# A change to a kernel

A Trainium2 kernel in raw Bass. Each change is traced through the code before it is run; then its result is given, and at the end why.

## The inputs

From the reference program:

~~~python
D_MODEL = 1024
BATCH = 1
SEQ = 1024
DEPTH = 1
HEAD_DIM = 64
Q_BLOCK = 128
EPS = 1e-6
A_HEADS = 8
A_W = A_HEADS * HEAD_DIM
B_HEADS = 8
B_W = B_HEADS * HEAD_DIM
B_Q_RANK = 256
B_KV_RANK = 128
IDX_HEADS = 8
IDX_DIM = 32
IDX_TOPK_MAX = 256
C_GROUPS = ((128, 1), (512, 4), (2048, 16))
C_HEADS_PER_GROUP = 4
C_HEADS = C_HEADS_PER_GROUP * len(C_GROUPS)
C_W = C_HEADS * HEAD_DIM
IN_WIDTHS = (A_W, A_W, A_W, A_HEADS, A_W,
             B_Q_RANK, B_KV_RANK, IDX_DIM, IDX_HEADS, B_W,
             C_W, C_W, C_W, C_W,
             D_MODEL, D_MODEL, D_MODEL)
D_IN = sum(IN_WIDTHS)
kernel_name = "hybrid_fox_dsa_dilated_gated"
F32 = jnp.float32
_drawn_inputs = setup_inputs
def setup_inputs(seed: int = 0) -> dict:
    key = jax.random.key(seed)
    ks = jax.random.split(key, 16)
    nrm = lambda k, shape, fan_in: jax.random.normal(k, shape, F32) * (fan_in ** -0.5)
    return {
        "x": jax.random.normal(ks[0], (BATCH, SEQ, D_MODEL), F32),
        "norm_g": 1.0 + 0.05 * jax.random.normal(ks[1], (DEPTH, D_MODEL), F32),
        "w_in": nrm(ks[2], (DEPTH, D_MODEL, D_IN), D_MODEL),
        "b_forget": 1.0 + 0.5 * jax.random.normal(ks[3], (DEPTH, A_HEADS), F32),
        "g_cq": 1.0 + 0.05 * jax.random.normal(ks[4], (DEPTH, B_Q_RANK), F32),
        "w_uq": nrm(ks[5], (DEPTH, B_Q_RANK, B_W), B_Q_RANK),
        "w_uq_idx": nrm(ks[6], (DEPTH, B_Q_RANK, IDX_HEADS * IDX_DIM), B_Q_RANK),
        "g_ckv": 1.0 + 0.05 * jax.random.normal(ks[7], (DEPTH, B_KV_RANK), F32),
        "w_ukv": nrm(ks[8], (DEPTH, B_KV_RANK, 2 * HEAD_DIM), B_KV_RANK),
        "w_a": nrm(ks[9], (DEPTH, A_W, D_MODEL), A_W),
        "w_b": nrm(ks[10], (DEPTH, B_W, D_MODEL), B_W),
        "w_c": nrm(ks[11], (DEPTH, C_W, D_MODEL), C_W),
        "w_o": nrm(ks[12], (DEPTH, D_MODEL, D_MODEL), D_MODEL),
        "final_g": 1.0 + 0.05 * jax.random.normal(ks[13], (D_MODEL,), F32),
    }
def setup_inputs(seed=0):
    import zlib
    import numpy as np
    out = dict(_drawn_inputs(seed))
    spreads = {}
    factors = {'g_ckv': 6.884}
    for name, (base, spread) in spreads.items():
        noise = np.random.default_rng([zlib.crc32(name.encode()), seed]).standard_normal(out[name].shape)
        drawn = base * np.exp(spread * noise) if base else spread * noise
        out[name] = __import__('jax').numpy.asarray(drawn.astype(out[name].dtype))
    for name, factor in factors.items():
        out[name] = (out[name] * factor).astype(out[name].dtype)
    return out
~~~

## The kernel

This version passes the check below. Parts that the changes do not touch are left out, as marked.

~~~python
from contextlib import ExitStack
import numpy as np
import concourse.bass as bass
from concourse import mybir
P = 128
D = 1024
T = 1024
KC = D // P
TB = T // P
HALF = 512
HD = 64
A_HEADS, B_HEADS, C_HEADS, IDX_HEADS = 8, 8, 12, 8
IDX_DIM = 32
TOPK = 256
PICKS = 6
BY_ACT = (4, 5)
EPS = 1e-6
SCALE = HD ** -0.5
C_GROUPS = ((128, 1), (512, 4), (2048, 16))
NEG = -1e30
CAUSAL = -1e38
WIDTHS = (("qa", 512), ("ka", 512), ("va", 512), ("fa", 8), ("za", 512), ("cq", 256), ("ckv", 128), ("kidx", 32),
          ("widx", 8), ("zb", 512), ("qc", 768), ("kc", 768), ("vc", 768), ("zc", 768), ("ga", D), ("gb", D), ("gc", D))
COL, at = {}, 0
# ... lines 25 to 29 left out
ALU = mybir.AluOpType
ACTF = mybir.ActivationFunctionType
RAW = 3
SPL = 3
EARLY = 1
RATE_B = 0.84
PTS = 4
RELUS = 3
IDX_BLOCKS = ((7,), (6,), (5,), (4,), (3, 2))
LOW = 32
ROWS = P
PW = 432
NCH = {"a": 4, "b": 4, "c": 6}
def c_slope(h):
    return float(np.float32(2.0 ** (-8.0 * (h + 1) / C_HEADS)))
def build_plan():
    plan, uses, blocks = [], [0] * 4, []
    count = {"ring": 0, "tp": 0, "hs": 0, "S": 0, "L": 0, "unit": 0, "z": 0, "zt": 0, "qk": 0}
    tiles, unit_of_tp, units_seen, last_split = {}, [], [], {}
    def use(b):
        uses[b] += 1
        return b, uses[b] - 1
    def ring():
        count["ring"] += 1
        return use(2 + count["ring"] % 2)
    def nxt(name, n=1):
        count[name] += n
        return count[name] - n
    def step(kind, **kw):
        plan.append((kind, kw))
        return kw
    later, defer = [], [False]
    def flush_later():
        while later:
            later.pop(0)()
    soon = []
    def flush_soon():
        while soon:
            soon.pop(0)()
    def split(br, c):
        for t in range(2):
            z = step("z_split", c=c, th=t, zn=count["z"] - 2 + t, hs=nxt("hs"), br=br)
            last_split[br, t] = z["hs"]
    def multiply(br, c, th):
        share = ring()
        step("share", br=br, c=c, th=th, u=share)
        step("z_product", br=br, c=c, th=th, zn=nxt("z"), share=share, held=last_split.get((br, th)))
    def shared(br, c):
        for th in range(2):
            share = ring()
            step("share", br=br, c=c, th=th, u=share)
            step("z_shared", br=br, c=c, th=th, zn=nxt("z"), share=share, held=last_split.get((br, th)))
        split(br, c)
    def tile_pieces(kind, c, src, chunks=KC, parts=1, **kw):
        u = [use(0), use(1)]
        tiles[kind, c] = u
# ... lines 86 to 117 left out
    def tile(*args, **kw):
        for _ in tile_pieces(*args, **kw):
            pass
    fill, owed = [], [0.0]
    def pump(pieces):
        waiting = len(soon)
        owed[0] += pieces
        while owed[0] >= 1 and fill:
            owed[0] -= 1
            flush_later()
            try:
                next(fill[0])
            except StopIteration:
                fill.pop(0)
                owed[0] += 1
                continue
            while waiting and soon:
                waiting -= 1
                soon.pop(0)()
        while waiting and soon:
            waiting -= 1
            soon.pop(0)()
        if not fill:
            owed[0] = 0.0
    def flush():
        while fill:
            pump(1)
        flush_later()
        flush_soon()
    picking = [("bit", n) for n in range(32)] + [("bound", 0), ("above", 0), ("above", 1), ("count", 0), ("equal", 0), ("equal", 1)]
    picking += [(kind, i) for i in range(2, TB) for kind in ("ties", "mask")]
    def pick():
        if picking:
            kind, n = picking.pop(0)
            step(kind, n=n)
# ... lines 153 to 158 left out
            def logits():
                x = units[s]
                x["slots"] = 2 if x["W"] > HALF else 1
                x.update(S=nxt("S", x["slots"]), L=nxt("L", 2), unit=nxt("unit"))
                units_seen.append(x)
                plan.append(("logits", x))
            def turn(x, groups):
                for g in x["groups"][groups]:
                    g.update(use=ring(), tp=nxt("tp"))
                    unit_of_tp.append(x)
                step("turn", unit=x, groups=groups)
# ... lines 170 to 209 left out
    def attend(br, after):
        units, before = [], {}
        for ch in range(NCH[br]):
            def next_fill(ch=ch):
                if br != "c" or ch:
                    flush()
                    fill.extend(qkv(br, ch + 1) if ch + 1 < NCH[br] else after())
            def v_turns(ch=ch):
                for half in range(2):
                    tiles["V" + br, ch, half] = ring()
                    step("v_turn", br=br, ch=ch, half=half, use=tiles["V" + br, ch, half])
            at = len(units)
            before.setdefault(at, []).append(next_fill)
            if br == "c" and ch == 0:
                before.setdefault(2, []).append(lambda: step("gates"))
                before.setdefault(4, []).append(lambda: step("gate_sums", u=[ring(), ring()]))
                before.setdefault(6, []).append(lambda: step("gate_split"))
            before.setdefault(at + 1, []).append(v_turns)
            if br == "a":
                for i in range(4):
                    def bcast(h=2 * ch + i % 2, th=i // 2):
                        tiles["negc", h, th] = ring()
                        step("c_bcast", h=h, th=th, u=tiles["negc", h, th])
                    before.setdefault(at - 5 + i if ch else (0, 0, 2, 3)[i], []).append(bcast)
            for b in range(TB):
                W = {0: P * min(b + 1, 2), 1: P * (b % 2 + 1), 2: P}[ch // 2] if br == "c" else P * (b + 1)
                units.append(dict(br=br, ch=ch, b=b, W=W))
        pair_run(units, before, 0.8)
    def qkv(br, ch, parts=1):
        return [tile_pieces(w + br, ch, "h", parts=parts) for w in "qkv"]
    def share_turns(br):
        for half in range(2):
            step("share_turn", br=br, half=half, use=ring(), hs=nxt("hs"))
# ... lines 243 to 262 left out
    def x_pair(first, kp):
        step("x_turn", parts=[(2 * kp, first, 2), (2 * kp + 1, first, 2)], use=use(kp), hs=nxt("hs"))
    def x_turns(chunks):
        for kc in chunks:
            step("x_turn", parts=[(kc, TB // 2, 4)], use=use(kc % 4), hs=nxt("hs"))
    def turn_back(half, parts, free=None):
        for i, part in enumerate(parts):
            a = step("back", half=half, part=part, use=use(i % 4) if free else ring())
            if part < 3:
                a["hs"] = nxt("hs")
    def tokens(tb, chunks=range(KC)):
        step("tokens", tb=tb, chunks=chunks)
# ... lines 275 to 310 left out
    def project(kind, c, th):
        if kind == "b_q":
            step(kind, c=c, th=th, u=ring())
        else:
            step(kind, c=c, th=th, u=ring(), hs=nxt("hs"))
            low[kind, c] = count["hs"]
    pump(2)
    for th in range(2):
# ... lines 319 to 326 left out
        def end():
            if h in (1, 2):
                project("i_q", 1, h - 1)
            pump(1)
# ... lines 331 to 340 left out
        for half in range(2):
# ... lines 342 to 348 left out
    defer[0] = False
    step("phase", name="c_merge")
    flush_later()
    while fill:
        pump(1)
        a = next(a for kind, a in reversed(plan) if kind == "block")
        b = blocks[a["n"]]
        if a["th"] == 0 and (b["kind"] == "gc" or b["base"] == 0 and (b["kind"] == "wc" or b["c"] in (2, 4))):
            pick()
    flush()
    assert not picking
# ... lines 360 to 374 left out
    for half in range(2):
# ... lines 376 to 379 left out
def hybrid_layer_kernel(nc, x, norm_g, w_in, b_forget, g_cq, w_uq, w_uq_idx, g_ckv, w_ukv, w_a, w_b, w_c, w_o, final_g,
                        out):
    plan, blocks, info = build_plan()
    tiles, units = info["tiles"], info["units"]
    with ExitStack() as ctx:
        def sb(name, shape, dt=F32, es=ctx):
            return es.enter_context(nc.sbuf_tensor(name, shape, dt))
        def psum(name, cols):
            return ctx.enter_context(nc.psum_tensor(name, [P, cols], F32))
        def sem(name):
            return ctx.enter_context(nc.semaphore(name))
        hs = sb("hs", [P, 2, KC, T], F32R)
        w_raw = sb("w_raw", [P, RAW, 4, P])
        w_hl = sb("w_hl", [P, SPL, 2, 4, P], F32R)
        score = sb("score", [P, P * TB * (TB + 1) // 2])
        rowsT = sb("rowsT", [ROWS, T], F32R)
        sel = sb("sel", [ROWS, A_HEADS, HD], F32R)
        ident = sb("ident", [P, P])
        tri_b = sb("tri_b", [P, P], BF16)
# ... lines 399 to 411 left out
        def at(kib, name, shape, dt=F32):
            with ExitStack() as es:
                if kib:
                    sb(name + "_below", [P, int(kib * 256)], F32, es)
                return sb(name, shape, dt, es)
# ... lines 417 to 426 left out
        f_raw, f_cum = at(92, "f_raw", [A_HEADS, T]), at(88, "f_cum", [A_HEADS, T])
# ... lines 428 to 432 left out
        Y = {"c": at(0, "yc", [P, 6, T]), "a": at(0, "ya", [P, 4, T]), "b": at(64, "yb", [P, 4, T])}
        Q = {"c": [at(k, f"qc{k}", [P, T]) for k in (24, 36)],
             "a": [at(k, f"qa{k}", [P, 2, T], F32R) for k in (80, 16)]}
        K = {"c": [at(k, f"kc{k}", [P, T]) for k in (28, 40)],
             "a": [at(k, f"ka{k}", [P, 2, T], F32R) for k in (88, 56)]}
        V = {"c": [at(k, f"vc{k}", [P, TB, P]) for k in (32, 44)], "a": [at(k, f"va{k}", [P, TB, P]) for k in (68, 24)],
             "b": at(96, "vb", [P, TB, HD])}
        VT = {"c": at(48, "vtc", [P, T]), "a": at(72, "vta", [P, T])}
        PR = {"c": at(52, "pc", [P, 2, 2 * P]), "a": at(28, "pa", [P, 2, T]), "b": at(32, "pb", [P, 2, T])}
        PT = {"c": at(54, "ptc", [P, 4, 4, P]), "a": at(36, "pta", [P, 4, 4, P]), "b": at(40, "ptb", [P, 4, 4, P])}
        idle_out, ties = at(96, "idle_out", [P, T], BF16), at(96, "ties", [P, T], F16)
        idle_out8, state = at(71, "idle_out8", [P, 6 * P], U8), at(71.75, "state", [P, 10, PICKS], I32)
        bits, cand, keep, pos, val, thr, over, above, carry, need = (state[:, i, :] for i in range(10))
        pos, val, thr, over, need = (t.bitcast(F32) for t in (pos, val, thr, over, need))
        bmc = at(62, "bmc", [P, 2, 2 * P])
        negc = [at(k, f"negc{k}", [P, T]) for k in (44, 48, 52, 64)]
        khb, qb, srow = at(80, "khb", [P, 2, T], F32R), at(88, "qb", [P, 2, 2, HALF], F32R), at(76, "srow", [P, T])
        statT, natS = at(24, "statT", [8, 3, T]), at(36, "natS", [P, TB, 3, 2, 4])
        eS, wS, shareN = at(37, "eS", [P, 3, TB, 4]), at(38, "wS", [P, 3, TB, 4]), at(39, "shareN", [P, TB, 3, 4])
        mxS = at(40, "mxS", [P, TB, 4])
        shareC, selC = at(64, "shareC", [ROWS, T], F32R), at(68, "selC", [ROWS, C_HEADS, HD], F32R)
        YH = {"c": at(0, "ych", [P, 6, T], F32R), "a": at(0, "yah", [P, 4, T], F32R), "b": at(64, "ybh", [P, 4, T], F32R)}
        YL = {"c": at(24, "ycl", [P, 6, T], F32R), "a": at(16, "yal", [P, 4, T], F32R), "b": at(0, "ybl", [P, 4, T], F32R)}
# ... lines 456 to 462 left out
        bank = [psum(f"bank{i}", HALF) for i in range(4)]
# ... lines 464 to 466 left out
        qb_dram = nc.dram_tensor("qb_scratch", [B_HEADS // 2, P, T], F32, kind="Internal").ap()
        kb_dram = nc.dram_tensor("kb_scratch", [P, 2, T], F32R, kind="Internal").ap()
        vb_dram = nc.dram_tensor("vb_scratch", [P, TB, HD], F32, kind="Internal").ap()
        m_dram = nc.dram_tensor("merged_scratch", [KC, P, T], F32, kind="Internal").ap()
        consts_in, fg_in, xo_in = sem("consts_in"), sem("fg_in"), sem("xo_in")
        x_in = [sem(f"x_in{i}") for i in range(TB)]
        m_stored, m_loaded = [sem(f"m_stored{i}") for i in range(2)], [sem(f"m_loaded{i}") for i in range(2)]
# ... lines 474 to 476 left out
        bank_full = [sem(f"bank_full{i}") for i in range(4)]
        bank_free = [sem(f"bank_free{i}") for i in range(4)]
        slot_full, slot_free, logit_ready = sem("slot_full"), sem("slot_free"), sem("logit_ready")
# ... lines 480 to 486 left out
        forget_sum, forget_log, gates_ready, bias_in = (sem(n) for n in
            ("forget_sum", "forget_log", "gates_ready", "bias_in"))
        cum_ready, kidx_high, kidx_low = sem("cum_ready"), sem("kidx_high"), sem("kidx_low")
        rows_zero, cum_high, cum_low = sem("rows_zero"), sem("cum_high"), sem("cum_low")
        qk_high = sem("qk_high")
        kv_spilled, q_spilled = sem("kv_spilled"), sem("q_spilled")
        relu_used, score_done = sem("relu_used"), sem("score_done")
        cand_ready, act_counted = sem("cand_ready"), sem("act_counted")
        bias_ready, sel_ready = sem("bias_ready"), sem("sel_ready")
# ... lines 496 to 504 left out
        ended = {e: sem(f"ended_{e}") for e in ("pe", "act", "dve", "pool")}
        def full(eng, u):
            eng.wait_ge(bank_full[u[0]], u[1] + 1)
        def freed(eng, u):
            eng.wait_ge(bank_free[u[0]], u[1] + 1)
        def claim(pe, u):
            if u[1]:
                pe.wait_ge(bank_free[u[0]], u[1])
        def phase_end(eng, name, k):
            if name == "pool":
                eng.sem_inc(ended[name], 1)
            else:
                eng.drain().then_inc(ended[name], 1)
            if name != "pe":
                for other in ended:
                    if other != name:
                        eng.wait_ge(ended[other], k)
        def block_done(eng, n):
            if blocks[n]["last"]:
                full(eng, blocks[n]["done"])
            else:
                eng.wait_ge(w_used, sum(not b["last"] for b in blocks[:n + 1]))
# ... lines 527 to 530 left out
            def cols(w, col, width=P):
                return w[rows, col:col + width].rearrange("(k p) c -> p k c", p=P)
# ... lines 533 to 540 left out
        def v_tokens(br, ch, t, b):
            g = ch // 2 if br == "c" else 0
            if g == 1:
                return t.rearrange("q (x r) -> q r x", r=4)[:, b // 2, (b % 2) * P:(b % 2 + 1) * P]
            return t[:, b * P:(b + 1) * P]
        def score_of(i):
            o = P * i * (i + 1) // 2
            return score[:, o:o + P * (i + 1)]
        def wo_of(half, cc):
            return wo_hl[half][:, (cc + KC // 2) % KC]
        def gate_of(br, c, th):
            if br == "b" and c == KC - 1:
                return last_gate[:, th * HALF:(th + 1) * HALF]
            return tm[:, 2 * (c % 2) + th, :]
        def logit_bias(u, hh):
            if u["br"] == "a":
                return negc[(2 * u["ch"] + hh) % 4][:, 0:u["W"]]
            if u["br"] == "b":
                return score_of(u["b"])
            return bmc[:, hh, 0:P] if u["ch"] // 2 == 2 else bmc[:, hh, 2 * P - u["W"]:2 * P]
        def stats_of(u, hh):
            if u["br"] == "c":
                h4 = 2 * (u["ch"] % 2) + hh
                return stat[:, u["ch"] // 2, u["b"], 0, h4:h4 + 1], stat[:, u["ch"] // 2, u["b"], 1, h4:h4 + 1]
            k, h = (u["L"] + hh) % 8, 2 * u["ch"] + hh
            return nmax[:, k:k + 1], den[:, u["b"], h:h + 1]
        def slot_of(u, hh):
            if u["slots"] == 2:
                return u["S"] + hh, slot[(u["S"] + hh) % 2][:, 0:u["W"]]
            return u["S"], slot[u["S"] % 2][:, hh * HALF:hh * HALF + u["W"]]
        def last_slot(u):
            return u["S"] + u["slots"] - 1
        steps = {}
        for kind, a in plan:
# ... lines 575 to 578 left out
        last_S, last_pv, last_logit = {}, {}, {}
        for u in units:
            last_S[u["br"], u["ch"]] = last_slot(u)
            last_pv[u["br"], u["ch"]] = u["pv"]
            last_logit[u["br"], u["ch"]] = u["L"] + 1
        units_c = [u for u in units if u["br"] == "c"]
        stat_uses = [a["use"] for a in steps["stat_turn"]]
        share_uses = {br: [a["use"] for a in steps["share_turn"] if a["br"] == br] for br in "cab"}
        shares = {"c": shareC, "a": rowsT, "b": rowsT}
        def turned_room(eng, grp):
            if grp["tp"] >= PTS:
                full(eng, info["unit_of_tp"][grp["tp"] - PTS]["pv"])
        def stat_rows(a):
            g, half = a["g"], a["half"]
            y, src = statT[:, g, :], bank[a["use"][0]][0:8, :]
            if g == 0:
                y = y[:, half * HALF:(half + 1) * HALF]
            elif g == 1:
                y = y.rearrange("q (x r) -> q r x", r=4)[:, 2 * half:2 * half + 2, :]
                src = src.rearrange("q (r x) -> q r x", r=2)
            else:
                y = y.rearrange("q (u c) -> q c u", c=16)[:, 8 * half:8 * half + 8, :]
                src = src.rearrange("q (c u) -> q c u", c=8)
            return y, src
# ... lines 603 to 636 left out
        def _(pool):
            g = nc.gpsimd
            chain = [0]
            def then(ins):
                chain[0] += 1
                ins.then_inc(pool_consts, 1)
                pool.wait_ge(pool_consts, chain[0])
# ... lines 644 to 663 left out
            def load_first_sums(branches):
                for c in range(2):
                    pool.wait_ge(m_stored[c], 16 * (KC // 2) * branches)
                    pool.dma_start(ms[:, c, :], m_dram[c]).then_inc(m_loaded[c], 16)
            def load_q(ch, half):
                src = qb_dram[ch][:, half * HALF:(half + 1) * HALF]
                pool.dma_start(qb[:, half, 1, :].bitcast(F32), src).then_inc(qb_in[half], 16)
            k = 0
            for kind, a in plan:
# ... lines 673 to 698 left out
                elif kind == "nat_split":
                    j = a["part"]
                    if j % 2:
                        kk = slice(2 * j, 2 * j + 2)
                        pool.wait_ge(nat_high, j + 1)
                        g.tensor_tensor(pw_hl[:, kk, 1, :], pw_raw[:, kk, :], pw_hl[:, kk, 0, :].bitcast(F32),
                                        ALU.subtract).then_inc(nat_low[1], 1)
                elif kind == "pw_split":
                    pool.wait_ge(pw_high, 1)
                    g.tensor_tensor(ix_hl[:, 1], ix_raw[:], ix_hl[:, 0].bitcast(F32), ALU.subtract).then_inc(pw_low, 1)
                    g.tensor_tensor(uq_hl[:, 1], uq_raw[:], uq_hl[:, 0].bitcast(F32), ALU.subtract).then_inc(pw_low, 1)
                    for r, s in ((0, 0), (1, 0), (2, 1)):
                        ins = g.tensor_tensor(ukv_hl[:, 1, r, :], ukv_raw[:, s, :], ukv_hl[:, 0, r, :].bitcast(F32),
# ... lines 712 to 719 left out
                elif kind == "b_q" and a["th"]:
                    freed(pool, a["u"])
                    pool.dma_start(qb_dram[a["c"]], bq_raw[:]).then_inc(q_spilled, 16)
                elif kind == "i_stage":
                    pool.wait_ge(low_ready, a["low"])
                    if a["h"] >= 2:
                        pool.wait_ge(slot_full, len(IDX_BLOCKS) * (a["h"] - 1))
# ... lines 727 to 755 left out
        def _(pe):
            def split_product(out_, wh, wl, mh, ml, start, stop):
                pe.matmul(out_, wh, mh, start=start, stop=False)
                pe.matmul(out_, wh, ml, start=False, stop=False)
                return pe.matmul(out_, wl, mh, start=False, stop=stop)
            k = 0
            for kind, a in plan:
# ... lines 763 to 853 left out
                elif kind == "i_dots":
# ... lines 855 to 862 left out
                    for i in a["rows"]:
                        W = (i + 1) * P
# ... lines 865 to 870 left out
                elif kind == "v_turn":
# ... lines 872 to 875 left out
                    for j in range(4):
                        ins = pe.transpose(bank[a["use"][0]][:, j * P:(j + 1) * P],
                                           v_tokens(br, a["ch"], VT[br][:], 4 * a["half"] + j), ident[:])
                    ins.then_inc(bank_full[a["use"][0]], 1)
                elif kind == "c_bcast":
                    pe.wait_ge(cum_low, 1)
                    pe.wait_ge(sel_ready, 1)
                    u, th = a["u"], a["th"]
                    claim(pe, u)
                    pe.matmul(bank[u[0]][:], sel[:, a["h"], 0:1].to_broadcast([ROWS, P]), rowsT[:, th * HALF:(th + 1) * HALF],
                              start=True, stop=True).then_inc(bank_full[u[0]], 1)
                elif kind == "logits":
                    br, W = a["br"], a["W"]
                    if br != "b" and a["b"] == 0:
                        for w in "qk":
                            for u in tiles[w + br, a["ch"]]:
# ... lines 892 to 1016 left out
        def _(act):
            A = nc.scalar.activation
            chain = [0]
            done = [0]
            def then(ins):
                chain[0] += 1
                ins.then_inc(act_chain, 1)
                act.wait_ge(act_chain, chain[0])
# ... lines 1025 to 1038 left out
            def split_nat(j):
                kk = slice(2 * j, 2 * j + 2)
                act.wait_ge(nat_in[j], 48)
                A(pw_hl[:, kk, 0, :], pw_raw[:, kk, :], ACTF.Copy).then_inc(nat_high, 1)
            k = counted = 0
            for kind, a in plan:
# ... lines 1045 to 1052 left out
                    def root(i):
                        act.wait_ge(var_ready, i + 1)
                        A(rstd[:, 1, i:i + 1], rstd[:, 0, i:i + 1], ACTF.Sqrt).then_inc(root_ready, 1)
# ... lines 1056 to 1087 left out
                elif kind == "back":
# ... lines 1089 to 1091 left out
                    if part < 3:
                        dst = ckv_hl[:, 0, ts] if part == 2 else cq_hl[:, 0, part, ts]
                        A(dst, bank[u[0]][:], ACTF.Copy, scale=gq[:, part:part + 1]).then_inc(high_ready, 1)
                    else:
                        A(kidx_hl[:, ts], bank[u[0]][:], ACTF.Copy).then_inc(kidx_high, 1)
                elif kind == "pw_split":
                    act.wait_ge(tok_full, TB)
# ... lines 1099 to 1109 left out
                elif kind == "gate_sums":
                    for half, u in enumerate(a["u"]):
                        full(act, u)
                        A(f_raw[:, half * HALF:(half + 1) * HALF], bank[u[0]][0:A_HEADS, :],
                          ACTF.Copy).then_inc(bank_free[u[0]], 1)
                elif kind == "gate_split":
                    act.wait_ge(cum_ready, 1)
                    act.wait_ge(rows_zero, 1)
                    A(rowsT[0:A_HEADS, :], f_cum[:], ACTF.Copy).then_inc(cum_high, 1)
                elif kind == "b_k":
                    for th, u in enumerate(a["u"]):
                        full(act, u)
                        A(iq_hl[1][:, 0, th * HALF:(th + 1) * HALF], bank[u[0]][:], ACTF.Copy).then_inc(high_ready, 1)
                elif kind == "b_v":
                    u = a["u"][0]
                    full(act, u)
                    A(v_st[:].rearrange("p b d -> p (b d)"), bank[u[0]][:], ACTF.Copy).then_inc(bank_free[u[0]], 1)
                elif kind == "q_split":
                    ch, half = a["ch"], a["half"]
                    act.wait_ge(qb_in[half], 16 * (ch + 1))
                    A(qb[:, half, 0, :], qb[:, half, 1, :].bitcast(F32), ACTF.Copy).then_inc(q_high, 1)
                elif kind in ("b_q", "i_q"):
                    c, th, u = a["c"], a["th"], a["u"]
# ... lines 1133 to 1142 left out
                    full(act, u)
                    A(dst[:, th * HALF:(th + 1) * HALF], bank[u[0]][:], ACTF.Copy, scale=scale).then_inc(done_sem, 1)
                elif kind == "i_dots":
                    act.wait_ge(slot_full, a["S"] + 1)
                    if a["n"] >= RELUS:
                        act.wait_ge(relu_used, a["n"] - RELUS + 1)
                    W = sum((i + 1) * P for i in a["rows"])
                    A(relu_t[:, a["n"] % RELUS, 0:W], slot[a["S"] % 2][:, 0:W], ACTF.Relu).then_inc(slot_free, 1)
                elif kind in ("qc", "qa", "kc", "ka", "vc", "va"):
# ... lines 1152 to 1156 left out
                        act.wait_ge(kv_spilled, 32)
                    elif what != "v" and a["c"] >= 2 and th == 0:
                        act.wait_ge(slot_full, last_S[br, a["c"] - 2] + 1)
                    full(act, a["u"][th])
                    if kind in ("qa", "ka"):
                        if kind == "ka" and a["c"] == 1 and th == 0:
                            for s in range(2):
                                act.wait_ge(m_stored[s], 16 * (KC // 2))
                        A(dst[:, 0, th * HALF:(th + 1) * HALF], bank[th][:], ACTF.Copy,
                          scale=SCALE if what == "q" else 1.0).then_inc(qk_high, 1)
                        continue
                    d, src = dst[:, th * HALF:(th + 1) * HALF], bank[th][:]
                    if br == "c" and a["c"] // 2 == 2:
                        d = dst[:].rearrange("p (c u) -> p u c", c=16)[:, 32 * th:32 * th + 32, :]
                        src = src.rearrange("p (u c) -> p u c", c=16)
                    A(d, src, ACTF.Copy, scale=SCALE if what == "q" else 1.0).then_inc(bank_free[th], 1)
                elif kind == "v_turn":
                    br = a["br"]
                    if a["ch"] >= 2 and a["half"] == 0:
                        full(act, last_pv[br, a["ch"] - 2])
                    full(act, a["use"])
                    A(V[br][a["ch"] % 2][:, 4 * a["half"]:4 * a["half"] + 4, :].rearrange("p b c -> p (b c)"), bank[a["use"][0]][:],
                      ACTF.Copy).then_inc(bank_free[a["use"][0]], 1)
                elif kind == "c_bcast":
                    if a["h"] >= 4:
                        act.wait_ge(logit_ready, last_logit["a", a["h"] // 2 - 2] + 1)
                    u, th = a["u"], a["th"]
                    full(act, u)
                    A(negc[a["h"] % 4][:, th * HALF:(th + 1) * HALF], bank[u[0]][:], ACTF.Copy,
                      scale=-1.0).then_inc(bank_free[u[0]], 1)
                elif kind == "logits":
                    if a["br"] == "c" and a["b"] == 0:
                        g = a["ch"] // 2
                        if a["ch"]:
                            act.wait_ge(logit_ready, last_logit["c", a["ch"] - 1] + 1)
                        else:
                            act.wait_ge(pool_consts, 12)
# ... lines 1194 to 1198 left out
                elif kind == "exp":
                    if a["unit"]:
                        full(act, units[a["unit"] - 1]["groups"][-1]["use"])
                    for hh in range(2):
                        act.wait_ge(logit_ready, a["L"] + hh + 1)
                        mx, dn = stats_of(a, hh)
                        ins = A(PR[a["br"]][:, hh, 0:a["W"]], slot_of(a, hh)[1], ACTF.Exp, bias=mx, scale=-1.0, accum_out=dn)
# ... lines 1206 to 1216 left out
                elif kind == "pv":
# ... lines 1218 to 1223 left out
                    else:
                        y = v_tokens(br, ch, y, b)
                    A(y, src, ACTF.Copy).then_inc(bank_free[a["pv"][0]], 1)
                elif kind == "bit":
                    act.wait_ge(cand_ready, a["n"] + 1)
                    for j in BY_ACT:
                        W = P * (j + 3)
# ... lines 1231 to 1234 left out
                elif kind == "stat_turn":
                    if a["half"] == 0:
                        full(act, a["use"])
                        y, src = stat_rows(a)
                        A(y, src, ACTF.Copy).then_inc(bank_free[a["use"][0]], 1)
                elif kind == "stat_back":
                    full(act, a["use"])
                    A(natS[:].rearrange("p i g a h -> p (i g a h)"), bank[a["use"][0]][:, 0:TB * 24],
                      ACTF.Copy).then_inc(bank_free[a["use"][0]], 1)
                    act.wait_ge(share_diff, 1)
                    A(eS[:], eS[:], ACTF.Exp).then_inc(share_exp, 1)
                elif kind == "share_turn":
                    full(act, a["use"])
                    act.wait_ge(rows_zero, 2 if a["br"] == "c" else 1)
                    n = C_HEADS if a["br"] == "c" else A_HEADS
                    A(shares[a["br"]][0:n, a["half"] * HALF:(a["half"] + 1) * HALF], bank[a["use"][0]][0:n, :],
                      ACTF.Copy).then_inc(high_ready, 1)
                elif kind == "z":
                    br, c, th = a["br"], a["c"], a["th"]
                    full(act, a["u"][th])
                    if a["held"] is not None:
                        act.wait_ge(low_ready, a["held"] + 1)
                    A(tm[:, 2 * th, :], bank[th][:], ACTF.Tanh, scale=0.5).then_inc(z_tanh, 1)
                elif kind == "z_early":
                    th = a["th"]
                    full(act, a["u"][th])
                    full(act, tiles["Va", NCH["a"] - 1, 1])
                    if a["c"]:
                        act.wait_ge(early_done, 2 * (a["c"] - 1) + th + 1)
                    A(tm_early[:, th, :], bank[th][:], ACTF.Tanh, scale=0.5).then_inc(z_tanh, 1)
                elif kind == "z_split":
                    th = a["th"]
                    act.wait_ge(z_mul, a["zn"] + 1)
                    A(YH[a["br"]][:, a["c"], th * HALF:(th + 1) * HALF], tm[:, 2 * th + 1, :], ACTF.Copy).then_inc(high_ready, 1)
                elif kind == "g":
                    br, c, th = a["br"], a["c"], a["th"]
# ... lines 1271 to 1301 left out
        def _(dve):
# ... lines 1303 to 1305 left out
            def then(ins):
                chain[0] += 1
                ins.then_inc(dve_chain, 1)
                dve.wait_ge(dve_chain, chain[0])
# ... lines 1310 to 1322 left out
            def next_bit(n):
                if n == 0:
                    dve.wait_ge(pool_causal, PICKS)
                    for j in range(PICKS):
                        W = P * (j + 3)
# ... lines 1328 to 1341 left out
            def count(j, op):
                W = P * (j + 3)
                return v.tensor_scalar(idle_out8[:, 0:W] if W <= 6 * P else idle_out[:, 0:W], score_of(j + 2),
                                       cand[:, j:j + 1].bitcast(F32), None, op, ALU.add, accum_out=val[:, j:j + 1])
            def low_of(dst, src, hi):
                v.tensor_tensor(dst, src, hi.bitcast(F32), ALU.subtract).then_inc(low_ready, 1)
            def zero_rows(rows):
                v.tensor_scalar(rows[:].rearrange("p (i t) -> p i t", t=P), ident[0:ROWS, :].unsqueeze(1).to_broadcast(
                    [ROWS, TB, P]), 0.0, None, ALU.mult).then_inc(rows_zero, 1)
            def spread(to, heads):
                d = to.shape[2]
                then(v.tensor_copy(to[:], ident[0:ROWS, 0:heads].unsqueeze(2).to_broadcast([ROWS, heads, d])))
                v.tensor_copy(to[LOW:LOW + heads], ident[LOW:LOW + heads, LOW:LOW + heads].unsqueeze(2).to_broadcast(
                    [heads, heads, d])).then_inc(sel_ready, 1)
            def m_split_low(cc):
                dve.wait_ge(m_high, cc + 1)
                v.scalar_tensor_tensor(hs[:, 1, cc, :], mT[:, cc, :], 0.25, hs[:, 0, cc, :].bitcast(F32), ALU.mult,
                                       ALU.subtract).then_inc(m_low, 1)
            k = 0
            for kind, a in plan:
                if kind == "phase":
                    k += 1
                    if k > 1:
                        phase_end(dve, "dve", k - 1)
                    if a["name"] == "x":
                        dve.wait_ge(pool_consts, 2)
                        zero_rows(rowsT)
                        spread(sel, A_HEADS)
                    if a["name"] == "b":
                        dve.wait_ge(pool_consts, 16)
                elif kind == "x_norm":
                    def variance(i):
                        dve.wait_ge(ssq_ready, i + 1)
                        v.tensor_scalar(rstd[:, 0, i:i + 1], ssq[:, i:i + 1], 1.0 / D, EPS, ALU.mult, ALU.add).then_inc(
                            var_ready, 1)
                    first, last = a["blocks"]
# ... lines 1378 to 1428 left out
                elif kind == "x_turn":
                    dve.wait_ge(high_ready, a["hs"] + 1)
                    b = a["use"][0]
                    for part, (kc, first, n) in enumerate(a["parts"]):
                        ts = slice(first * P, (first + n) * P)
                        ins = v.scalar_tensor_tensor(hs[:, 1, kc, ts], bank[b][:, part * n * P:(part + 1) * n * P],
                                                     gn[:, kc:kc + 1], hs[:, 0, kc, ts].bitcast(F32), ALU.mult,
                                                     ALU.subtract)
                    ins.then_inc(bank_free[b], 1)
                    if a["hs"] == 2 * KC - 1:
                        for x_turn in steps["x_turn"]:
# ... lines 1440 to 1444 left out
                elif kind == "gates":
                    dve.wait_ge(bias_in, 16)
                    v.tensor_tensor(f_sum[:], fnat, f_bias[:, 0:1, :].to_broadcast([P, TB, A_HEADS]), ALU.add).then_inc(
                        forget_sum, 1)
                    dve.wait_ge(forget_sum, 1)
                    dve.wait_ge(forget_log, 1)
                    v.scalar_tensor_tensor(fnat, f_sum[:], 0.0, f_log[:], ALU.min, ALU.subtract).then_inc(gates_ready, 1)
                elif kind == "gate_sums":
                    for u in a["u"]:
                        freed(dve, u)
                    v.tensor_tensor_scan(f_cum[:], f_raw[:], f_raw[:], 0.0, ALU.add, ALU.min).then_inc(cum_ready, 1)
                elif kind == "gate_split":
                    dve.wait_ge(cum_high, 1)
                    v.tensor_tensor(rowsT[LOW:LOW + A_HEADS, :], f_cum[:], rowsT[0:A_HEADS, :].bitcast(F32),
                                    ALU.subtract).then_inc(cum_low, 1)
                elif kind in ("qa", "ka"):
                    th, ts = a["th"], slice(a["th"] * HALF, (a["th"] + 1) * HALF)
                    t = (Q if kind == "qa" else K)["a"][a["c"] % 2]
                    dve.wait_ge(qk_high, a["n"] + 1)
                    v.scalar_tensor_tensor(t[:, 1, ts], bank[th][:], SCALE if kind == "qa" else 1.0, t[:, 0, ts].bitcast(F32),
                                           ALU.mult, ALU.subtract).then_inc(bank_free[th], 1)
                elif kind == "b_k":
                    for th, u in enumerate(a["u"]):
# ... lines 1468 to 1473 left out
                elif kind == "q_split":
                    ch, half = a["ch"], a["half"]
                    dve.wait_ge(q_high, 2 * ch + half + 1)
                    v.tensor_tensor(qb[:, half, 1, :], qb[:, half, 1, :].bitcast(F32), qb[:, half, 0, :].bitcast(F32),
                                    ALU.subtract).then_inc(q_low, 1)
                elif kind == "i_q":
                    c, th, u = a["c"], a["th"], a["u"]
# ... lines 1481 to 1500 left out
                        dve.wait_ge(relu_used, a["n"] + 1)
                        dve.sem_inc(score_done, len(a["rows"]))
                elif kind == "logits":
                    for hh in range(2):
                        slope = 2.0 ** (-(2 * a["ch"] + hh + 1)) if a["br"] == "b" else 1.0
                        s, o = slot_of(a, hh)
                        dve.wait_ge(slot_full, s + 1)
                        if a["br"] == "a" and a["b"] in (0, 4):
                            freed(dve, tiles["negc", 2 * a["ch"] + hh, a["b"] // 4])
                        if a["br"] == "c" and a["b"] == 0:
                            dve.wait_ge(bias_ready, 2 * a["ch"] + hh + 1)
                        if a["br"] == "a":
                            diagonal = o[:, a["W"] - P:a["W"]]
                            then(v.tensor_tensor(diagonal, diagonal, tri_b[:], ALU.add))
                        v.tensor_tensor_reduce(o, o, logit_bias(a, hh), -slope, 0.0, ALU.add, ALU.min,
                                               stats_of(a, hh)[0]).then_inc(logit_ready, 1)
                elif kind == "bit":
                    next_bit(a["n"])
# ... lines 1519 to 1678 left out
_INS = ["x", "norm_g", "w_in", "b_forget", "g_cq", "w_uq", "w_uq_idx", "g_ckv", "w_ukv", "w_a", "w_b", "w_c", "w_o",
        "final_g"]
_OUTS = [((1, T, D), "float32")]
def kernel(**inputs):
# ... lines 1683 to 1688 left out
    for name in _INS:
        a = _np.ascontiguousarray(inputs[name])
        arrays[f"in_{name}_dram"] = a
        args.append(nc.dram_tensor(f"in_{name}_dram", a.shape, _mybir.dt.from_np(a.dtype), kind="ExternalInput").ap())
    for i, (shape, dtype) in enumerate(_OUTS):
        dt = _mybir.dt.from_np(_np.dtype(dtype))
        args.append(nc.dram_tensor(f"out_{i}_dram", shape, dt, kind="ExternalOutput").ap())
# ... lines 1696 to 1699 left out
~~~

## The check

Each version is built for the chip and then run in the instruction-level simulator with its race detector on. The run must end, and the outputs must be finite and agree with the reference within bounds. A version can fail by a data race, a semaphore race, a deadlock, NaN or inf, wrong values, a read of memory that it has not written, or a refusal by the build. The simulator fills memory that was never written with NaN and refuses most reads of bytes that still belong to an earlier tile.

## Change 1, to the kernel above

~~~diff
--- before.py
+++ after.py
@@ -223,14 +223,11 @@
             if br == "c" and ch == 0:
                 before.setdefault(2, []).append(lambda: step("gates"))
                 before.setdefault(4, []).append(lambda: step("gate_sums", u=[ring(), ring()]))
-                before.setdefault(6, []).append(lambda: step("gate_split"))
+                before.setdefault(6, []).append(lambda: step("gate_row", h=1))
             before.setdefault(at + 1, []).append(v_turns)
             if br == "a":
-                for i in range(4):
-                    def bcast(h=2 * ch + i % 2, th=i // 2):
-                        tiles["negc", h, th] = ring()
-                        step("c_bcast", h=h, th=th, u=tiles["negc", h, th])
-                    before.setdefault(at - 5 + i if ch else (0, 0, 2, 3)[i], []).append(bcast)
+                for h in range(2 * ch, 2 * ch + 2) if ch else ():
+                    before.setdefault(at - 7 + 2 * (h % 2), []).append(lambda h=h: step("gate_row", h=h))
             for b in range(TB):
                 W = {0: P * min(b + 1, 2), 1: P * (b % 2 + 1), 2: P}[ch // 2] if br == "c" else P * (b + 1)
                 units.append(dict(br=br, ch=ch, b=b, W=W))
@@ -349,10 +346,14 @@
     defer[0] = False
     step("phase", name="c_merge")
     flush_later()
+    shares_done = False
     while fill:
         pump(1)
         a = next(a for kind, a in reversed(plan) if kind == "block")
         b = blocks[a["n"]]
+        if b["kind"] == "wc" and not shares_done:
+            shares_done = True
+            step("gate_row", h=0)
         if a["th"] == 0 and (b["kind"] == "gc" or b["base"] == 0 and (b["kind"] == "wc" or b["c"] in (2, 4))):
             pick()
     flush()
@@ -392,6 +393,8 @@
         w_raw = sb("w_raw", [P, RAW, 4, P])
         w_hl = sb("w_hl", [P, SPL, 2, 4, P], F32R)
         score = sb("score", [P, P * TB * (TB + 1) // 2])
+        with ExitStack() as es:
+            negc_rows = sb("negc_rows", [P, T], F32, es)
         rowsT = sb("rowsT", [ROWS, T], F32R)
         sel = sb("sel", [ROWS, A_HEADS, HD], F32R)
         ident = sb("ident", [P, P])
@@ -445,7 +448,7 @@
         bits, cand, keep, pos, val, thr, over, above, carry, need = (state[:, i, :] for i in range(10))
         pos, val, thr, over, need = (t.bitcast(F32) for t in (pos, val, thr, over, need))
         bmc = at(62, "bmc", [P, 2, 2 * P])
-        negc = [at(k, f"negc{k}", [P, T]) for k in (44, 48, 52, 64)]
+        negc = [at(64, "negc64", [P, T]), negc_rows, at(48, "negc48", [P, T]), at(52, "negc52", [P, T])]
         khb, qb, srow = at(80, "khb", [P, 2, T], F32R), at(88, "qb", [P, 2, 2, HALF], F32R), at(76, "srow", [P, T])
         statT, natS = at(24, "statT", [8, 3, T]), at(36, "natS", [P, TB, 3, 2, 4])
         eS, wS, shareN = at(37, "eS", [P, 3, TB, 4]), at(38, "wS", [P, 3, TB, 4]), at(39, "shareN", [P, TB, 3, 4])
@@ -467,6 +470,7 @@
         qb_dram = nc.dram_tensor("qb_scratch", [B_HEADS // 2, P, T], F32, kind="Internal").ap()
         kb_dram = nc.dram_tensor("kb_scratch", [P, 2, T], F32R, kind="Internal").ap()
         vb_dram = nc.dram_tensor("vb_scratch", [P, TB, HD], F32, kind="Internal").ap()
+        cum_dram = nc.dram_tensor("cum_scratch", [A_HEADS, T], F32, kind="Internal").ap()
         m_dram = nc.dram_tensor("merged_scratch", [KC, P, T], F32, kind="Internal").ap()
         consts_in, fg_in, xo_in = sem("consts_in"), sem("fg_in"), sem("xo_in")
         x_in = [sem(f"x_in{i}") for i in range(TB)]
@@ -487,7 +491,7 @@
         forget_sum, forget_log, gates_ready, bias_in = (sem(n) for n in
             ("forget_sum", "forget_log", "gates_ready", "bias_in"))
         cum_ready, kidx_high, kidx_low = sem("cum_ready"), sem("kidx_high"), sem("kidx_low")
-        rows_zero, cum_high, cum_low = sem("rows_zero"), sem("cum_high"), sem("cum_low")
+        rows_zero, cum_stored, negc_in = sem("rows_zero"), sem("cum_stored"), [sem(f"negc_in{i}") for i in range(4)]
         qk_high = sem("qk_high")
         kv_spilled, q_spilled = sem("kv_spilled"), sem("q_spilled")
         relu_used, score_done = sem("relu_used"), sem("score_done")
@@ -581,6 +585,7 @@
             last_S[u["br"], u["ch"]] = last_slot(u)
             last_pv[u["br"], u["ch"]] = u["pv"]
             last_logit[u["br"], u["ch"]] = u["L"] + 1
+        last_share_c = [a["u"] for a in steps["share"] if a["br"] == "c"][-1]
         units_c = [u for u in units if u["br"] == "c"]
         stat_uses = [a["use"] for a in steps["stat_turn"]]
         share_uses = {br: [a["use"] for a in steps["share_turn"] if a["br"] == br] for br in "cab"}
@@ -720,6 +725,17 @@
                 elif kind == "b_q" and a["th"]:
                     freed(pool, a["u"])
                     pool.dma_start(qb_dram[a["c"]], bq_raw[:]).then_inc(q_spilled, 16)
+                elif kind == "gate_sums":
+                    pool.wait_ge(cum_ready, 1)
+                    pool.dma_start(cum_dram, f_cum[:]).then_inc(cum_stored, 16)
+                elif kind == "gate_row":
+                    h = a["h"]
+                    pool.wait_ge(cum_stored, 16)
+                    if h == 0:
+                        full(pool, last_share_c)
+                    if h >= 4:
+                        pool.wait_ge(logit_ready, last_logit["a", h // 2 - 2] + 1)
+                    pool.dma_start(negc[h % 4][:], cum_dram[h:h + 1, :].to_broadcast([P, T])).then_inc(negc_in[h % 4], 16)
                 elif kind == "i_stage":
                     pool.wait_ge(low_ready, a["low"])
                     if a["h"] >= 2:
@@ -877,13 +893,6 @@
                         ins = pe.transpose(bank[a["use"][0]][:, j * P:(j + 1) * P],
                                            v_tokens(br, a["ch"], VT[br][:], 4 * a["half"] + j), ident[:])
                     ins.then_inc(bank_full[a["use"][0]], 1)
-                elif kind == "c_bcast":
-                    pe.wait_ge(cum_low, 1)
-                    pe.wait_ge(sel_ready, 1)
-                    u, th = a["u"], a["th"]
-                    claim(pe, u)
-                    pe.matmul(bank[u[0]][:], sel[:, a["h"], 0:1].to_broadcast([ROWS, P]), rowsT[:, th * HALF:(th + 1) * HALF],
-                              start=True, stop=True).then_inc(bank_full[u[0]], 1)
                 elif kind == "logits":
                     br, W = a["br"], a["W"]
                     if br != "b" and a["b"] == 0:
@@ -1110,12 +1119,8 @@
                 elif kind == "gate_sums":
                     for half, u in enumerate(a["u"]):
                         full(act, u)
-                        A(f_raw[:, half * HALF:(half + 1) * HALF], bank[u[0]][0:A_HEADS, :],
-                          ACTF.Copy).then_inc(bank_free[u[0]], 1)
-                elif kind == "gate_split":
-                    act.wait_ge(cum_ready, 1)
-                    act.wait_ge(rows_zero, 1)
-                    A(rowsT[0:A_HEADS, :], f_cum[:], ACTF.Copy).then_inc(cum_high, 1)
+                        A(f_raw[:, half * HALF:(half + 1) * HALF], bank[u[0]][0:A_HEADS, :], ACTF.Copy,
+                          scale=-1.0).then_inc(bank_free[u[0]], 1)
                 elif kind == "b_k":
                     for th, u in enumerate(a["u"]):
                         full(act, u)
@@ -1177,13 +1182,6 @@
                     full(act, a["use"])
                     A(V[br][a["ch"] % 2][:, 4 * a["half"]:4 * a["half"] + 4, :].rearrange("p b c -> p (b c)"), bank[a["use"][0]][:],
                       ACTF.Copy).then_inc(bank_free[a["use"][0]], 1)
-                elif kind == "c_bcast":
-                    if a["h"] >= 4:
-                        act.wait_ge(logit_ready, last_logit["a", a["h"] // 2 - 2] + 1)
-                    u, th = a["u"], a["th"]
-                    full(act, u)
-                    A(negc[a["h"] % 4][:, th * HALF:(th + 1) * HALF], bank[u[0]][:], ACTF.Copy,
-                      scale=-1.0).then_inc(bank_free[u[0]], 1)
                 elif kind == "logits":
                     if a["br"] == "c" and a["b"] == 0:
                         g = a["ch"] // 2
@@ -1245,7 +1243,7 @@
                     A(eS[:], eS[:], ACTF.Exp).then_inc(share_exp, 1)
                 elif kind == "share_turn":
                     full(act, a["use"])
-                    act.wait_ge(rows_zero, 2 if a["br"] == "c" else 1)
+                    act.wait_ge(rows_zero, 1 if a["br"] == "c" else 2)
                     n = C_HEADS if a["br"] == "c" else A_HEADS
                     A(shares[a["br"]][0:n, a["half"] * HALF:(a["half"] + 1) * HALF], bank[a["use"][0]][0:n, :],
                       ACTF.Copy).then_inc(high_ready, 1)
@@ -1365,7 +1363,6 @@
                         phase_end(dve, "dve", k - 1)
                     if a["name"] == "x":
                         dve.wait_ge(pool_consts, 2)
-                        zero_rows(rowsT)
                         spread(sel, A_HEADS)
                     if a["name"] == "b":
                         dve.wait_ge(pool_consts, 16)
@@ -1452,11 +1449,7 @@
                 elif kind == "gate_sums":
                     for u in a["u"]:
                         freed(dve, u)
-                    v.tensor_tensor_scan(f_cum[:], f_raw[:], f_raw[:], 0.0, ALU.add, ALU.min).then_inc(cum_ready, 1)
-                elif kind == "gate_split":
-                    dve.wait_ge(cum_high, 1)
-                    v.tensor_tensor(rowsT[LOW:LOW + A_HEADS, :], f_cum[:], rowsT[0:A_HEADS, :].bitcast(F32),
-                                    ALU.subtract).then_inc(cum_low, 1)
+                    v.tensor_tensor_scan(f_cum[:], f_raw[:], f_raw[:], 0.0, ALU.add, ALU.max).then_inc(cum_ready, 1)
                 elif kind in ("qa", "ka"):
                     th, ts = a["th"], slice(a["th"] * HALF, (a["th"] + 1) * HALF)
                     t = (Q if kind == "qa" else K)["a"][a["c"] % 2]
@@ -1501,12 +1494,14 @@
                         dve.wait_ge(relu_used, a["n"] + 1)
                         dve.sem_inc(score_done, len(a["rows"]))
                 elif kind == "logits":
+                    if a["br"] == "a" and (a["ch"], a["b"]) == (NCH["a"] - 1, 0):
+                        zero_rows(rowsT)
                     for hh in range(2):
                         slope = 2.0 ** (-(2 * a["ch"] + hh + 1)) if a["br"] == "b" else 1.0
                         s, o = slot_of(a, hh)
                         dve.wait_ge(slot_full, s + 1)
-                        if a["br"] == "a" and a["b"] in (0, 4):
-                            freed(dve, tiles["negc", 2 * a["ch"] + hh, a["b"] // 4])
+                        if a["br"] == "a" and a["b"] == 0:
+                            dve.wait_ge(negc_in[(2 * a["ch"] + hh) % 4], 16 * (a["ch"] // 2 + 1))
                         if a["br"] == "c" and a["b"] == 0:
                             dve.wait_ge(bias_ready, 2 * a["ch"] + hh + 1)
                         if a["br"] == "a":
~~~

### Trace

1. Hunks in order.
 - Plan: `gate_split` becomes `gate_row` h=1 at unit 6 of branch c. The `c_bcast` steps go (one `ring()` each, four per chunk). `gate_row` for heads 2 to 7 sits at units `at - 7` and `at - 5`.
 - c_merge: one `gate_row` h=0 at the first `wc` block.
 - Buffers: `negc_rows` is allocated and freed just before `rowsT`. `negc` moves from KiB 44, 48, 52, 64 to 64, `negc_rows`, 48, 52. DRAM `cum_dram` [8, T] is new.
 - Semaphores: `cum_high`, `cum_low` out; `cum_stored` and four `negc_in` in; `last_share_c` is new.
 - Pool: stores `f_cum` and loads broadcast rows. PE and ACT lose `c_bcast`.
 - ACT: `f_raw` is negated; on DVE the scan's `ALU.min` becomes `ALU.max`.
 - DVE: `zero_rows(rowsT)` moves from phase x to branch a, ch 3, b 0. The `rows_zero` values 1 and 2 swap, and logits wait on `negc_in`.

2. Sign. Before, the gate was `min(f_sum, 0) - f_log`, the scan was min(state + raw, raw), and the copy to `negc` scaled by -1. Now raw is negated at the PSUM read, and the scan is max(state + r, r) from 0.0. The intended log-sigmoid is not positive, so r is not negative and the max picks state + r, as the min picked it before. `logit_bias` receives the same -cum. The fp32 row now moves by DMA instead of as a high and low pair through a matmul, so no precision is lost.

3. Storing `f_cum`. DVE waits both `freed` banks before the scan and increments `cum_ready`; Pool waits `cum_ready` at 1, then stores 8 x 1024 fp32. Every `gate_row` waits `cum_stored` at 16. The Trainium skill's DMA page says that only the full 16 means that all data landed, and h=1 is the only step that can reach it early. It waits the full 16, so the read from DRAM is ordered. `f_cum` at KiB 88 to 92 is reused by `ka88`; Pool has waited for the store before its next `phase_end`, which closes reuse in a later phase. Writers of that range inside the rest of the c phase are left out.

4. Load operand. `cum_dram[h:h+1, :].to_broadcast([P, T])` is 128 reads of one 4 KiB row; the destination is [128, 1024] fp32 with 128 partitions outermost. A source may repeat. Both sides are fp32, and the queue is Pool's. Shapes and dtypes agree.

5. Where does `negc_rows` lie? It takes 4096 bytes per partition and its stack closes at once, so `rowsT` (also 128 x 1024 x 4 bytes) takes the same place, by the mechanism that `at` uses. No permanent space is added. Heads 1 and 5 use it. Its first write is in branch c; the old users of `rowsT` before branch a's shares were the zeroing, which is moved, and `gate_split` and `c_bcast`, both removed.

6. Is `rowsT` zeroed before the last read of head 5? Head 5 is ch 2, hh 1. Its `tensor_tensor_reduce` calls precede ch 3, b 0 on DVE if logits follow unit order, which `pair_run` (left out) decides. The DVE is one in-order queue: an earlier read streams its operand before a later instruction writes. The load for head 5 has completed, since DVE waited `negc_in[1]` at 32 in ch 2. No later head maps to index 1 (the next would be 9). This is a write after a read on one engine, not a read after a write, so the DRAIN warning about stale reads does not bear on it.

7. `rows_zero`. The c shares wait 1 and the a and b shares wait 2. The c call for `shareC` is in lines left out, but c shares are merged in c_merge, before ch 3 of branch a, where the `rowsT` call runs. Both increments come from DVE in order, so 1 means `shareC` and 2 means both. ACT writes `rowsT[0:8]` after 2. Unused partitions are zeros, not old `negc` rows, because `zero_rows` covers all 128 partitions and 1024 columns. `ident`, its source, was waited for in phase x.

8. `sel_ready`. The removed `c_bcast` waited it at 1 on PE. `spread(sel, ...)` still runs in phase x and the a shares read `sel` far later, after ACT's share row has waited `rows_zero` at 2, an increment DVE makes after several phase drains. The order survives.

9. `negc_in` counts. ch 0 waits 16 on indices 0 and 1; ch 1 waits 16 on 2 and 3; ch 2 waits 32 on 0 and 1; ch 3 waits 32 on 2 and 3. Loads per index are h and h+4, two each. The second waits `logit_ready` past the last logit of ch `h // 2 - 2`, which itself waited the first load, so two loads never share a semaphore in flight. With b=0 only, later units inherit the order on DVE.

10. Could Pool hang on those waits? h=4 is placed at unit 9 and needs ch 0, units 0 to 7; h=7 is placed at unit 19 and needs ch 1, up to unit 15. Those logits stand earlier. Heads 2 and 3 at units 1 and 3 need only `cum_stored`.

11. Head 0 overwrites `shareC` at KiB 64 to 68. `full(pool, last_share_c)` waits the last c share, and PE matmuls complete in program order, so all reads of `shareC` are over. Does Pool wait for a share that stands later in the plan? `pump` takes the first `wc` piece, then runs whatever was waiting in `soon`, and only afterwards is `gate_row` added. A share left pending by the last `zc` piece is thus planned first, if `merge` (left out) queues it that way. `bmc` ends at 64 and `selC` starts at 68, so neither is hit. Tenants in the omitted declarations cannot be checked.

12. Heads 2 and 3 go to 48 to 56 during branch a, and Pool may run ahead to the phase boundary. The merged stores that `ka` of chunk 1 waits for guard `ka56`, at 56 to 64, which does not overlap. `pta` ends at 44, `qa16` at 24, `va24` at 28. The old code used 48 and 52 in the same phase.

13. PSUM: each removed `c_bcast` took its claim, its `bank_full` and its `bank_free` together, and the plan renumbers uses. Sixteen ring uses go, leaving no orphan increment in the printed lines.

14. Weighing. No printed line gives a fault. The riskiest access is the h=0 load over `shareC`, closed by `full(pool, last_share_c)`; next is the zeroing over `negc_rows`, closed by DVE order after the `negc_in` wait. Residual risk is in omitted tenants and users of removed names. The forecast is that the version passes.

Verdict before the run: it passes the check (chance of passing: 80 in 100).

### Result

The version failed with a data race.

~~~text
RaceCondition: Single-core race (core 0)
WRITE(ka88) without proper synchronization with prior op READ(f_cum) that updates cum_stored to 16, but this WRITE only waited on cum_stored >= 0. The prior op is SDMA packets on SWDGE queue 0 (qPoolDynamic) engines 0,1,2,3,4,5,6,7 (#39 on engine 0).
Prior Instruction I-643 :  PL DMACopy wait:S[cum_ready]>=1 out=[dt.float32@cum_scratch_set:[[1024, 8], [1, 1024]]] in=[dt.float32@f_cum_set:[[1024, 8], [1, 1024]]] queue=qPoolDynamic mode=Copy oob_is_err=True cce_op=AluOpType.bypass single_packet=False ant_dge_precooked=False  update:S[cum_stored]+=16
Current Instruction I-10987 : ACT Activation wait:S[bank_full0]>=25 out=[dt.float32r@ka88_set:[[2048, 128], [1, 512]]] in=[dt.float32@bank0_set:[[512, 128], [1, 512]], 0, 1, 0] func=ActivationFunctionType.Copy  update:S[qk_high]++1
~~~

## Trying a fix

The message sets ACT's write of `ka88` (I-10987, waiting `bank_full0` at 25) against Pool's store of `f_cum` (I-643), whose end raises `cum_stored` to 16. `f_cum` fills KiB 88 to 92; `ka88` fills 88 to 96, and its high half, which ACT writes, is exactly 88 to 92. Formerly only ACT and DVE read `f_cum`, and ACT waited `cum_ready` in `gate_split`. The line `pool.dma_start(cum_dram, f_cum[:])` added a reader whose end only Pool awaits, in `gate_row`; step 3 counted on a phase boundary that evidently does not intervene. A repair must make ACT wait `cum_stored` at 16 before chunk 0's first `ka` copy. That place delays only the overwriting engine. DVE's low half at 92 to 96 misses `f_cum`; no other printed store shows this slip.

~~~diff
--- before.py
+++ after.py
@@ -1165,4 +1165,6 @@
                     full(act, a["u"][th])
                     if kind in ("qa", "ka"):
+                        if kind == "ka" and a["c"] == 0 and th == 0:
+                            act.wait_ge(cum_stored, 16)
                         if kind == "ka" and a["c"] == 1 and th == 0:
                             for s in range(2):
~~~

The wait covers the whole store, and the store itself follows `cum_ready`, so ACT's write comes after both the scan and the DMA read. The `th` 1 copy and later chunks follow on ACT in order. `cum_stored` has one increment of 16, so no count shifts. A deadlock would need Pool's store to depend on this `ka`; `gate_sums` stands at unit 4 of branch c, earlier. The main risk is a second race that the first hid, in omitted tenants of the moved rows. Chance of passing: 82 in 100.

The patched version failed with a data race.

~~~text
RaceCondition: Single-core race (core 0)
WRITE(rowsT) without proper synchronization with prior op READ(negc_rows) which is DVE instruction #1044, but this WRITE is only synchronized with DVE instructions through #1043.
Prior Instruction I-14885 : DVE TENSOR_TENSOR_REDUCE_ADD_MIN wait:S[dve_chain]>=377 out=[dt.float32@slot1_set:[[1024, 128], [1, 1024]], dt.float32@nmax_set+7:[[8, 128], [1, 1]]] in=[dt.float32@slot1_set:[[1024, 128], [1, 1024]], dt.float32@negc_rows_set:[[1024, 128], [1, 1024]], 0, -1] isa_opcode=174 verify=True op_name=TENSOR_TENSOR_REDUCE_ADD_MIN rd1_en=True subdim=0 shape=CustomDveShape.TTSS imm2=0.0 row=1 perf_max=0 stateful=False 
[cut]
~~~

### A second try, on top of the first

The first fault is gone; another that it hid now shows. The message sets DVE instruction #1044 (I-14885), reading `negc_rows`, against a write of `rowsT` synchronized with DVE only through #1043; the current instruction is cut. It is likely `zero_rows(rowsT)` at chunk 3, block 0: ACT's later write waits for that zeroing. The prior's `W` is 1024 and it reads index 1, which fits head 5 in block 7 of chunk 2, the last logit before the zeroing. Step 6 took queue order for completion, but `slot_full` and `negc_in` tell DVE nothing of #1044, whose completion raises `logit_ready`. The change moved the zeroing there over shared bytes. DVE must wait `logit_ready` through chunk 2's last logit: `last_logit` plus 1, the count that `gate_row` uses.

~~~diff
--- before.py
+++ after.py
@@ -1498,4 +1498,5 @@
                 elif kind == "logits":
                     if a["br"] == "a" and (a["ch"], a["b"]) == (NCH["a"] - 1, 0):
+                        dve.wait_ge(logit_ready, last_logit["a", a["ch"] - 1] + 1)
                         zero_rows(rowsT)
                     for hh in range(2):
~~~

`last_logit` holds `L + 1`, so the wait counts every logit up to chunk 2's second head, #1044 included. Those increments precede the wait in DVE's own queue, so it cannot deadlock if logits follow unit order, and later increments are ordered after it. No count or space changes. ACT and the low rows follow through `rows_zero` and `high_ready`. A third hidden fault in omitted tenants or share lines remains possible, though the run already passed most of branch a. Chance of passing: 85 in 100.

The patched version passed the check.

The last run confirms that both waits together pass the check; it was not run on a chip. The first wait alone removed the `ka88` race but left the `rowsT` race; the second was not tested alone. The patch cures both and keeps the change whole. That no phase boundary intervenes was inferred from the first message, since the lines that place the tile are left out. The second message's current instruction is cut; that it is the zeroing is an inference, which the pass with a wait placed just before the zeroing bears out.

## Why change 1 failed

The deciding rule for the store: the Trainium skill's DMA page says that only the full 16 shows that a DMA is done, and for this check that completion has to be known, directly or through a chain, to the compute engine that overwrites the source. `full(act, a["u"][th])` reports the matmul into the bank, not Pool's store. Before the change, `f_cum` had no DMA reader; its readers were ACT itself and DVE's `gate_split`, and later DVE logits raise `logit_ready`, which ACT's `exp` awaits.

For the zeroing the check asks for a completed wait even between two instructions of one engine: queue order is not completion. Before the change `zero_rows(rowsT)` ran in phase x, and no `negc` row shared its bytes.

Chip harm from the first pair is unclear: nothing orders the pair, but the store is planned earlier, at unit 4 of branch c. For the second pair no chip harm is shown: DVE's queue is in order and the zeroing comes after the read, so the second wait may do no more than satisfy the check.

The trace in hindsight. Step 3 had the right pair of uses of KiB 88 to 92 and went wrong in closing it: "Pool has waited for the store before its next `phase_end`, which closes reuse in a later phase." It assumed that the `ka` tile of chunk 0 falls after a phase step. The printed `fill.extend(qkv(br, ch + 1) if ch + 1 < NCH[br] else after())` lets other tiles fill the last chunk of branch c, and `step("phase", name="c_merge")` comes later. `after` is left out, so the printed code does not fix the place, but looking for one chain from the store to ACT would have found none.

Step 12 compared tenants only against the new rows at KiB 48 to 56 and did not return to 88. Steps 6 and 14 let DVE order alone close the zeroing of `rowsT` over head 5's row in `negc_rows`. The first try's run shows that the check does not accept this, and the patched version passes with a wait on the last logit of chunk 2. The counts in steps 9, 10 and 13 hold: two loads per index, units 1, 3, 9 and 19, sixteen ring uses.

To carry over. When a change makes a DMA a new reader of an aliased buffer, find each compute engine's first write of those bytes for the next tenant and demand proof of that DMA's completion, such as a wait on its full count, that reaches that engine, directly or through a chain. Credit a phase barrier only after showing that it stands before that write, since fill work may be planned ahead of it. When a write on the same engine reuses bytes just read, look for a wait on that read's completion or an explicit drain as well, since this check asks for one or the other.
